# A change to a kernel

A Trainium2 kernel in raw Bass. Each change is traced through the code before it is run; then its result is given, and at the end why.

## The inputs

From the reference program:

~~~python
D_MODEL = 1024
BATCH = 1
SEQ = 2048
DEPTH = 1
CHUNK = 64
RET_HEADS = 4
RET_DK = 128
RET_DV = 128
GDN_HEADS = 4
GDN_DK = 128
GDN_DV = 128
CONV_WIDTH = 4
D_FF = 4 * D_MODEL
ROPE_BASE = 10000.0
NORM_EPS = 1e-6
RET_QK_W = RET_HEADS * RET_DK
RET_W = RET_HEADS * RET_DV
GDN_QK_W = GDN_HEADS * GDN_DK
GDN_W = GDN_HEADS * GDN_DV
MIX_W = RET_W + GDN_W
CONV_CH = 2 * GDN_QK_W + GDN_W
D_IN = 2 * RET_QK_W + 2 * RET_W + 2 * GDN_QK_W + 2 * GDN_W + 2 * GDN_HEADS
N_MOD = 6
kernel_name = "hybrid_retention_gdn_adaln_block"
_drawn_inputs = setup_inputs
def setup_inputs(seed: int = 0) -> dict:
    key = jax.random.key(seed)
    ks = jax.random.split(key, 20)
    f32 = jnp.float32
    nrm = lambda k, shape, s: jax.random.normal(k, shape, f32) * s
    dt = jnp.exp(jax.random.uniform(ks[7], (DEPTH, GDN_HEADS), f32, np.log(1e-3), np.log(1e-1)))
    return {
        "x": nrm(ks[0], (BATCH, SEQ, D_MODEL), 1.0),
        "c": nrm(ks[1], (BATCH, D_MODEL), 1.0),
        "ada_w": nrm(ks[2], (DEPTH, D_MODEL, N_MOD * D_MODEL), 0.5 * D_MODEL ** -0.5),
        "ada_b": nrm(ks[3], (DEPTH, N_MOD * D_MODEL), 0.02),
        "norm_mix_w": 1.0 + nrm(ks[4], (DEPTH, D_MODEL), 0.02),
        "w_in": nrm(ks[5], (DEPTH, D_MODEL, D_IN), D_MODEL ** -0.5),
        "conv_w": nrm(ks[6], (DEPTH, CONV_WIDTH, CONV_CH), CONV_WIDTH ** -0.5),
        "a_log": jnp.log(jax.random.uniform(ks[8], (DEPTH, GDN_HEADS), f32, 1.0, 16.0)),
        "dt_bias": dt + jnp.log(-jnp.expm1(-dt)),
        "ret_norm_w": 1.0 + nrm(ks[9], (DEPTH, RET_W), 0.02),
        "gdn_norm_w": 1.0 + nrm(ks[10], (DEPTH, GDN_DV), 0.02),
        "w_out": nrm(ks[11], (DEPTH, MIX_W, D_MODEL), MIX_W ** -0.5),
        "norm_mlp_w": 1.0 + nrm(ks[12], (DEPTH, D_MODEL), 0.02),
        "w_ff1": nrm(ks[13], (DEPTH, D_MODEL, D_FF), D_MODEL ** -0.5),
        "w_ff2": nrm(ks[14], (DEPTH, D_FF, D_MODEL), D_FF ** -0.5),
        "norm_final_w": 1.0 + nrm(ks[15], (D_MODEL,), 0.02),
    }
def setup_inputs(seed=0):
    import zlib
    import numpy as np
    out = dict(_drawn_inputs(seed))
    spreads = {}
    factors = {'norm_mix_w': 8.0,
     'a_log': 2.884,
     'ret_norm_w': 28.47,
     'gdn_norm_w': 27.304,
     'norm_mlp_w': 21.592,
     'norm_final_w': 7.884}
    for name, (base, spread) in spreads.items():
        noise = np.random.default_rng([zlib.crc32(name.encode()), seed]).standard_normal(out[name].shape)
        drawn = base * np.exp(spread * noise) if base else spread * noise
        out[name] = __import__('jax').numpy.asarray(drawn.astype(out[name].dtype))
    for name, factor in factors.items():
        out[name] = (out[name] * factor).astype(out[name].dtype)
    return out
~~~

## The kernel

This version passes the check below. Parts that the changes do not touch are left out, as marked.

~~~python
from contextlib import ExitStack
import numpy as np
import concourse.bass as bass
from concourse import mybir
ACT = mybir.ActivationFunctionType
ALU = mybir.AluOpType
AX = mybir.AxisListType
F32 = mybir.dt.float32
F32R = mybir.dt.float32r
P = 128
D = 1024
SEQ = 2048
NT = 512
NB = SEQ // NT
KT = D // P
HEADS = 4
# ... lines 17 to 21 left out
DK = 128
TAPS = 4
HIST = TAPS - 1
UNIT = 8
GK, GQ, GV, RK, RQ, RV, RG, GZ = range(UNIT)
FFG = 4
NG = FF // P // FFG
NRAW = 2
HALVES = 4
LEVELS = 7
SLOTS = 64
PAR_MASK = 32
PAR = PAR_MASK + P
(C_RETW, C_GDNW, C_QDEC, C_KDEC, C_SDEC) = range(12, 17)
GSTEPS = 19
RING = 4
PROJ, OUT, FF1, FF2 = range(4)
def dense_plan():
# ... lines 40 to 45 left out
    for n in range(UNITS + 1):
# ... lines 47 to 50 left out
        elif n == UNITS:
            new = [(OUT, b - 1, j, 0) for j in range(KT)]
            one, two = zip(*[ff(b - 1, g) for g in range(NG)])
# ... lines 54 to 58 left out
        elif u == 0:
            o = [(OUT, b - 1, j, 0) for j in range(KT)]
            one, two = ff(b - 1, 0)
            new = p[0:4] + o + p[4:8] + one + two
            per = [3] * SLOTS
        elif u < HEADS - 1:
            new = []
            for g in (2 * u - 1, 2 * u):
                one, two = ff(b - 1, g)
                at = 0 if g % 2 else 4
# ... lines 69 to 84 left out
TILES, WINDOWS = dense_plan()
TILE_AT = {t: g for g, t in enumerate(TILES)}
def steps(n, s):
    first, per = WINDOWS[n]
    at = first + sum(per[:s])
# ... lines 90 to 97 left out
GROUP_OF, TAKEN = [], []
for _tile in TILES:
    GROUP_OF.append(len(TAKEN))
    _kind, _b, _x, _y = _tile
    if _kind == PROJ:
        TAKEN.append(("proj_evac", UNIT * _b + _x + 1))
    elif _kind == OUT:
        TAKEN.append(("out_evac", KT * _b + _x + 1))
    elif _kind == FF1:
        TAKEN.append(("ff1_evac", NG * FFG * _b + FFG * _x + _y + 1))
    else:
        TAKEN.append(("ff2_evac", 2 * NG * FFG * _b + 2 * FFG * _x + 2 * _y + 1))
# ... lines 110 to 115 stand in the diff
RING_AT = {}
for _b in range(NB):
    if _b + 1 < NB:
# ... lines 119 to 123 left out
RING_USES = sorted(RING_AT, key=RING_AT.get)
def ring_free(at):
    kind, b, j = RING_USES[at]
    if kind == "sq":
        return "sq_ready", KT * NORM["h", b] + j + 1
    if kind == "xn":
        return "xn_ready", KT * SPLIT["h", b] + j + 1
    return "ms_lo", (2 * HEADS - 1) * b + j + 1
# ... lines 132 to 140 stand in the diff
front_start conv_steps tanh_k tanh_q tanh_v tanh_rg tanh_gz y_k y_q y_v y_rg y_gz
swap_k swap_q rot_cos_k rot_sin_k rot_cos_q rot_sin_q rot_k rot_q
# ... lines 143 to 146 left out
negc_ready gfac gvar rvar silu_v mod_steps gates_done kd_ready ks_out r_ready tr_out vnew_ready upd_out g_state o2_out
ro_steps rsq rpow ro_t go_steps gsq gpow go_t
mix_r mix_g mix_l mr_kept mg_kept ring0 ring1 ring2 ring3 ms_hi ms_lo
o_ready o_dma0 o_dma1 o_dma2 o_dma3 x1_in x1_lo_in x1_hi_in
""".split()
def build(nc, xT, w_all, w_gate, ada_w, c_col, ada_b, norms, par, masks, cos, sin, gate_par, out):
    ctx = ExitStack()
    with ctx:
        def sb(name, shape, dt=F32):
# ... lines 156 to 163 stand in the diff
        hid = sb("hid", [P, 2, FFG, NT], F32R)
        ffs = sb("ffs", [P, 2, NT])
        ffr = sb("ffr", [P, NT])
        xr = sb("xr", [P, RING, NT])
        late_hidden = nc.sbuf_tensor("hid_late", [P, 2, FFG, NT], F32R)
        hid_late = late_hidden.__enter__()
        late_hidden.__exit__(None, None, None)
        mixing = sb("mixing", [P, 16, NT])
        (yk, sqk, sqq, gs, LT, orr, th, swp,
         yq, yv, knat, kT, vnat, Dm, attn, og) = (mixing[:, i, :] for i in range(16))
        T, U, X, Lm, bD = yk, yv, sqk, sqq, gs
# ... lines 175 to 182 left out
        io = sb("io", [P, 4, NT])
        row1 = sb("row1", [P, NT])
        cs = sb("cs", [P, 2, NT])
        consts = sb("consts", [P, 4, P])
        lmask = sb("lmask", [P, LEVELS, P])
        para = sb("para", [P, HEADS, PAR])
        gb = sb("gb", [P, 2, HEADS, 2 * SUB])
        states = sb("states", [P, 2, HEADS, P])
        hist = sb("hist", [P, HEADS, 3 * HIST])
# ... lines 192 to 197 stand in the diff
        mod = ab[:, 0:48]
        A1, B1, GA, A2, B2, GM, WF = (ab[:, 48 + i * KT:48 + (i + 1) * KT] for i in range(7))
        ccol = ab[:, 104:112]
        adab = ab[:, 112:160]
        nrm = small[:, 0:24]
# ... lines 203 to 213 left out
        scol = small[:, 208:216]
        acc = ctx.enter_context(nc.psum_tensor("acc", [P, 2, 512], F32))
        pm = ctx.enter_context(nc.psum_tensor("pm", [P, 6, 512], F32))
        bA, bB, bC, bD_, bE, bF = (pm[:, i, :] for i in range(6))
# ... lines 218 to 236 left out
        sqrow, dg = row1[:, :], io[:, 2, :]
        gateT = io[:, 3, :]
# ... lines 239 to 251 stand in the diff
            return hid_late if b == NB - 1 and g % 2 else hid
        def ring_in(key):
            at = RING_AT[key]
            return RINGSEM[at % RING], 16 * (at // RING + 1), xr[:, at % RING, :]
        @block.sync
        def _(e):
            e.dma_start(ab[:, 104:112], c_col).then_inc(S["mod_par_in"], 16)
            e.dma_start(ab[:, 112:160], ada_b).then_inc(S["mod_par_in"], 16)
            e.dma_start(nrm, norms).then_inc(S["mod_par_in"], 16)
            e.dma_start(gpar, gate_par).then_inc(S["mod_par_in"], 16)
            e.dma_start(consts[:, :, :], masks[:, 0:4, :]).then_inc(S["const_in"], 16)
            e.dma_start(wg[:, :, :], w_gate).then_inc(S["const_in"], 16)
            def load(g):
# ... lines 265 to 287 stand in the diff
                g, k = divmod(d, KT)
                kind, b, i, y = TILES[g]
                half = k // 4
                local = 2 * g + half
# ... lines 292 to 295 left out
                if kind == FF2:
                    first, last = k % 4 == 0, k % 4 == 3
                    group += half
                if first and group >= 2:
                    name, count = TAKEN[group - 2]
# ... lines 301 to 308 stand in the diff
                        e.wait_ge(S["ms_lo"], (2 * HEADS - 1) * b + k + 1)
                    elif i == 0:
                        e.wait_ge(S["mix_l"], 2 * (b + 1))
# ... lines 312 to 318 stand in the diff
                        e.wait_ge(S["hid_lo"], NG * FFG * b + FFG * i + k + 1)
                bank = acc[:, group % 2, :]
                slot = local % HALVES
                at = k % 4
                whi = w2[:, 0, slot, at * P:(at + 1) * P]
                wlo = w2[:, 1, slot, at * P:(at + 1) * P]
                e.matmul(bank, whi, x[:, 0, :], start=first, stop=False)
                e.matmul(bank, whi, x[:, 1, :], start=False, stop=False)
# ... lines 327 to 329 left out
            def column_sums(n, bank):
                e.wait_ge(S["sq_added"], (KT - 1) * (n + 1))
                for t in range(SUB):
                    m = e.matmul(bank[:, 2 * t:2 * t + 2], sub(sqrow, t), ones[:, 0:2], start=True, stop=True)
                m.then_inc(S["colsum_ready"], 1)
            def row_everywhere(n, bank):
# ... lines 336 to 342 stand in the diff
                    m = e.matmul(bank[0:8, :], wgs[:, 0, k, :], hT[:, 1, k, :], start=False, stop=k == KT - 1)
                m.then_inc(S["gate_rows"], 1)
            def gate_columns(m, bank):
                e.wait_ge(S["gate_copied"], m + 1)
                turn(bank, gateT).then_inc(S["gate_out"], 1)
            def four(bank, lhs, rhs):
# ... lines 349 to 355 left out
            def mix(n, s):
                u = n % HEADS
                if s == 8:
                    e.wait_ge(S["gstrict"], n + 1)
                    for t in range(SUB):
                        m = e.matmul(sub(bA, t), sub(gs, t), upper, start=True, stop=True)
                    m.then_inc(S["d_out"], 1)
                    for j, mask in enumerate((upper, strict, ones)):
                        m = e.matmul(bB[:, 4 * j:4 * j + 4], mask, decay_of(n), start=True, stop=True)
                    m.then_inc(S["gc_out"], 1)
# ... lines 366 to 371 stand in the diff
                        e.wait_ge(S["row_kept"], count)
                    turn(bC, rot[:, 0, :])
                    turn(bD_, pr[:, RV - RK, :]).then_inc(S["rt_out"], 1)
                if s == 11:
# ... lines 376 to 382 left out
                    turn(bB, yv).then_inc(S["gt_out"], 1)
                if s == 13:
                    e.wait_ge(S["rot_q"], n + 1)
                    e.wait_ge(S["d_exp"], n + 1)
                    four(bA, rot[:, 0, :], rot[:, 1, :]).then_inc(S["s_out"], 1)
# ... lines 388 to 396 left out
                if s in (16, 19, 23, 27):
                    t = (16, 19, 23, 27).index(s)
                    e.wait_ge(S["r_state"], SUB * n + t)
                    e.matmul(sub(bC, t), sub(rot[:, 1, :], t), s_ret(n), start=True, stop=True).then_inc(S["r_cross"], 1)
# ... lines 401 to 418 left out
                if 24 <= s <= 44 and s % 4 == 0:
# ... lines 420 to 426 left out
                    if l < LEVELS - 1:
                        four(bB, U, X).then_inc(S["y_out"], 1)
                    else:
                        four(bF, X, U).then_inc(S["y_out"], 1)
                if s == 36:
                    e.wait_ge(S["ro_steps"], 6 * n + 6)
                    turn(bC, orr).then_inc(S["ro_t"], 1)
                if s in range(46, 62, 4):
# ... lines 435 to 438 left out
                    e.matmul(sub(bB, t), sub(kT, t), s_gdn(n), start=True, stop=True).then_inc(S["ks_out"], 1)
# ... lines 440 to 444 left out
                if s in range(49, 65, 4):
                    t = (s - 49) // 4
                    e.wait_ge(S["vnew_ready"], SUB * n + t + 1)
                    if t == 0:
                        e.wait_ge(S["kd_ready"], n + 1)
                        e.wait_ge(S["ro_steps"], 6 * n + 6)
                        if u == 0 and n:
                            e.wait_ge(S["xn_ready"], KT * (SPLIT["m", n // HEADS - 1] + 1))
# ... lines 453 to 455 left out
                    e.matmul(sub(bA, t), sub(attn, t), rv_[:, 1, :], start=True, stop=True).then_inc(S["o2_out"], 1)
            def turned_out(n):
# ... lines 458 to 480 stand in the diff
            for n in range(UNITS + 1):
                b, u = n // HEADS, n % HEADS
                for s in range(SLOTS):
# ... lines 484 to 501 left out
                    if u == 2 and b + 1 < NB:
                        if s == 40:
                            e.wait_ge(S["mix_r"], n + 1)
                            column_sums(NORM["h", b + 1], bC)
                        if s == 43:
                            row_everywhere(NORM["h", b + 1], bC)
                    if u == 3 and b + 1 < NB:
                        if s == 29:
                            e.wait_ge(S["ro_steps"], 6 * n + 2)
# ... lines 511 to 516 stand in the diff
        def _(e):
            def hi(local):
                tile = local // 2
                e.wait_ge(RAWSEM[tile % NRAW], 16 * (tile // NRAW + 1))
                if local >= HALVES:
                    e.wait_ge(S["w_used"], local - HALVES + 1)
                e.activation(w2[:, 0, local % HALVES, :], raw[:, tile % NRAW, local % 2 * NT:(local % 2 + 1) * NT],
                             ACT.Copy).then_inc(S["w_hi"], 1)
            def square(n, j, x):
                kind, b = NORMS[n]
                if j == 0 and n:
                    e.wait_ge(S["colsum_ready"], n)
                    before, at = NORMS[n - 1]
                    if before == "f":
                        e.wait_ge(S["o_ready"], KT * (at + 1))
                    else:
                        e.wait_ge(S["xn_ready"], KT * (SPLIT[before, at] + 1))
# ... lines 534 to 537 left out
                    e.wait_ge(S["sq_added"], (KT - 1) * n + j - 2)
                dst = sqrow if j == 0 else io[:, j % 2, :]
                e.activation(dst, x, ACT.Square).then_inc(S["sq_ready"], 1)
# ... lines 541 to 547 stand in the diff
                e.activation(dst[:, 0, j, :], io[:, 2 + j % 2, :], ACT.Copy).then_inc(S["h_hi"], 1)
            def next_h(b, j):
                if j == 0:
                    e.wait_ge(S["w_used"], used((PROJ, HEADS * b - 1, UNIT - 1, 0)))
                modulated(SPLIT["h", b], hT, A1, B1, j)
# ... lines 553 to 558 stand in the diff
                e.activation(gu, gu, ACT.Exp, scale=-1.0).then_inc(S["gate_exp"], 1)
                e.activation(gbt, gbt, ACT.Exp, scale=-1.0).then_inc(S["gate_exp"], 1)
            def evac(g):
                _, n, i, _ = TILES[g]
# ... lines 563 to 608 left out
            def ring_load(kind, b, j):
                key = (kind, b, j)
                at = RING_AT[key]
                if at >= RING:
                    name, count = ring_free(at - RING)
                    e.wait_ge(S[name], count)
# ... lines 615 to 621 left out
                    e.dma_start(dst, mixed_kept[b, j]).then_inc(sem, 16)
                else:
                    e.dma_start(dst, xT[b, :, j, :]).then_inc(sem, 16)
# ... lines 625 to 630 stand in the diff
            def front(m, s):
                if s == 41:
                    e.wait_ge(S["proj_evac"], UNIT * m + RK + 1)
                    e.wait_ge(S["rot_q"], m)
                    e.wait_ge(S["r_upd"], m)
                    e.activation(swp[0:64, :], pr[64:128, 0, :], ACT.Copy).then_inc(S["swap_k"], 1)
                    e.activation(swp[64:128, :], pr[0:64, 0, :], ACT.Copy).then_inc(S["swap_k"], 1)
                if s == 44:
                    e.wait_ge(S["conv_steps"], 12 * m + 4)
                    e.activation(tanh_at[GV], conv_at[GV], ACT.Tanh, scale=0.5).then_inc(S["tanh_v"], 1)
                if s == 47:
                    e.wait_ge(S["proj_evac"], UNIT * m + RQ + 1)
                    e.wait_ge(S["rot_k"], m + 1)
                    e.activation(swp[0:64, :], pr[64:128, 1, :], ACT.Copy).then_inc(S["swap_q"], 1)
                    e.activation(swp[64:128, :], pr[0:64, 1, :], ACT.Copy).then_inc(S["swap_q"], 1)
                if s == 48:
                    e.wait_ge(S["conv_steps"], 12 * m + 8)
                    e.wait_ge(S["y_out"], (LEVELS - 1) * m)
                    e.activation(tanh_at[GQ], conv_at[GQ], ACT.Tanh, scale=0.5).then_inc(S["tanh_q"], 1)
                if s == 53:
                    e.wait_ge(S["conv_steps"], 12 * m + 12)
                    e.wait_ge(S["mr_kept"], 16 * m)
                    e.activation(tanh_at[GK], conv_at[GK], ACT.Tanh, scale=0.5).then_inc(S["tanh_k"], 1)
            def mix(n, s):
                u = n % HEADS
                if s == 8:
                    e.wait_ge(S["d_out"], n + 1)
                    e.activation(Dm, bA, ACT.Exp).then_inc(S["d_exp"], 1)
# ... lines 659 to 682 left out
                if 22 <= s <= 42 and s % 4 == 2:
                    l = (s - 22) // 4 + 1
                    if l > 1:
                        e.wait_ge(S["y_out"], (LEVELS - 1) * n + l - 1)
                        e.wait_ge(S["t_turned"], (LEVELS - 2) * n + l - 1)
                        e.activation(U, bF, ACT.Copy).then_inc(S["u_turned"], 1)
                    e.wait_ge(S["x_out"], (LEVELS - 1) * n + l)
                    e.activation(X, bE, ACT.Copy).then_inc(S["x_ready"], 1)
# ... lines 691 to 693 left out
                if s == 38:
                    e.wait_ge(S["mix_r"], n + 1)
                    e.dma_start(mixed_kept[n // HEADS, u], ymix).then_inc(S["mr_kept"], 16)
                if s in range(47, 63, 4):
# ... lines 698 to 701 left out
                    e.activation(rv_[:, 1, :], sub(bE, t), ACT.Copy,
                                 scale=beta_of(n)[:, t:t + 1]).then_inc(S["vnew_ready"], 1)
# ... lines 704 to 707 left out
            e.activation(scol, ccol, ACT.Exp, scale=-1.0).then_inc(S["silu_c"], 1)
            e.activation(negA, gpar[:, 0:4], ACT.Exp).then_inc(S["silu_c"], 1)
            e.wait_ge(S["const_in"], 32)
            e.activation(wgs[:, 0, :, :], wg[:, :, :], ACT.Copy).then_inc(S["wg_split"], 1)
# ... lines 712 to 733 stand in the diff
                    for d in steps(n, s):
                        dense(d)
# ... lines 736 to 741 left out
                    if u == 0 and b >= 2 and s in (7, 8, 9):
                        for j in {7: (0, 1, 2, 3), 8: (4, 5), 9: (6, 7)}[s]:
                            e.wait_ge(S["o_ready"], KT * (b - 2) + j + 1)
                            e.dma_start(out[b - 2, :, j, :], io[:, j % 4, :]).then_inc(OSEM[j % 4], 16)
                            if j == 3:
                                e.dma_start(x1[:, 0:4, :], xT[b - 1, :, 0:4, :]).then_inc(S["x1_lo_in"], 16)
                            if j == 7:
                                e.dma_start(x1[:, 4:8, :], xT[b - 1, :, 4:8, :]).then_inc(S["x1_hi_in"], 16)
# ... lines 750 to 752 left out
                    if u == 2 and b + 1 < NB:
# ... lines 754 to 756 left out
                        if 10 <= s < 10 + 3 * KT and (s - 10) % 3 == 0:
                            j = (s - 10) // 3
                            sem, count, x = ring_in(("sq", b + 1, j))
                            e.wait_ge(sem, count)
# ... lines 761 to 773 left out
                    if u == 3:
                        if s == 0 and b + 1 < NB:
# ... lines 776 to 781 left out
                            e.dma_start(cs[:, 0, :], cos[b + 1]).then_inc(S["cs_in"], 16)
                            e.dma_start(cs[:, 1, :], sin[b + 1]).then_inc(S["cs_in"], 16)
                        if b and b + 1 < NB and s < 4:
# ... lines 785 to 790 stand in the diff
                            mixed_high(b, s - 54)
                        if 57 <= s < 60:
# ... lines 793 to 795 left out
            for j in range(KT):
                e.wait_ge(S["o_ready"], KT * (NB - 1) + j + 1)
                e.dma_start(out[NB - 1, :, j, :], io[:, j % 4, :]).then_inc(OSEM[j % 4], 16)
# ... lines 799 to 801 left out
        def _(e):
            one = 1.0
            def scaled_sums(n, bank):
                e.wait_ge(S["colsum_ready"], n + 1)
                e.tensor_scalar(ms, bank[:, 0:2 * SUB:2], 1.0 / D, EPS, ALU.mult, ALU.add).then_inc(S["ms_ready"], 1)
# ... lines 807 to 809 left out
            def add_square(n, j):
# ... lines 811 to 813 left out
                e.tensor_tensor(sqrow, sqrow, io[:, j % 2, :], ALU.add).then_inc(S["sq_added"], 1)
            def normed(hn, row, j, x):
                if j >= 2:
                    e.wait_ge(S["hf_ready"], KT * hn + j - 1)
                e.tensor_tensor(io[:, j % 2, :], x, row, ALU.mult).then_inc(S["xn_ready"], 1)
            def next_normed(b, j):
                if j == 0:
                    e.wait_ge(S["row_kept"], KEPT["h", b])
                sem, count, x = ring_in(("xn", b, j))
# ... lines 823 to 892 left out
            def front(m, s):
                u = m % HEADS
                if s == 39:
                    e.wait_ge(S["proj_evac"], UNIT * m + 3)
                    e.wait_ge(S["conv_steps"], 12 * m)
                    h3 = hist[:, u, :].rearrange("p (a c) -> p a c", a=3)
                    e.tensor_scalar(pg[:, :, 0:HIST], h3, one, None, ALU.mult).then_inc(S["front_start"], 1)
                    e.wait_ge(S["front_start"], 2 * m + 1)
                    e.tensor_scalar(h3, pg[:, :, NT:NT + HIST], one, None, ALU.mult).then_inc(S["front_start"], 1)
                    e.wait_ge(S["front_start"], 2 * m + 2)
                    conv(m, 0, GV, (0, 1))
                if s == 41:
                    conv(m, 0, GV, (2, 3))
                if s == 42:
                    e.wait_ge(S["lvl_mask"], (LEVELS - 1) * m)
                    conv(m, 1, GQ, (0, 1))
                if s == 43:
                    conv(m, 1, GQ, (2, 3))
                    e.wait_ge(S["cs_in"], 32 + 32 * (m // HEADS))
                if s == 45:
                    rotate(m, 0, S["swap_k"], S["rot_sin_k"], S["rot_cos_k"], S["rot_k"])
                if s == 47:
                    e.wait_ge(S["x_out"], (LEVELS - 1) * m)
                    conv(m, 2, GK, (0, 1))
                if s == 51:
                    conv(m, 2, GK, (2, 3))
                if s == 52:
                    rotate(m, 1, S["swap_q"], S["rot_sin_q"], S["rot_cos_q"], S["rot_q"])
                if s == 55:
                    twice_silu(S["tanh_k"], m, yk, tanh_at[GK], conv_at[GK], S["y_k"])
# ... lines 923 to 1056 left out
            def dense(d):
# ... lines 1058 to 1079 left out
                if kind == FF2 and k % 4 == 3:
# ... lines 1081 to 1087 left out
                    e.scalar_tensor_tensor(out=x1[:, o, :], in0=acc[:, (GROUP_OF[g] + k // 4) % 2, :],
                                           scalar=GM[:, o:o + 1], in1=x1[:, o, :], op0=ALU.mult,
                                           op1=ALU.add).then_inc(S["ff2_evac"], 1)
                    if i == NG - 1 and o >= 2:
                        add_square(NORM["f", b], o - 1)
            e.memset(mhalf, -0.5).then_inc(S["host_consts"], 1)
            e.memset(states[:, :, :, :], 0.0).then_inc(S["host_consts"], 1)
            e.memset(hist[:, :, :], 0.0).then_inc(S["host_consts"], 1)
            e.wait_ge(S["silu_c"], 2)
            e.wait_ge(S["mod_par_in"], 64)
            e.tensor_scalar(negA, negA, -1.0, None, ALU.mult).then_inc(S["silu_v"], 1)
            e.tensor_scalar(scol, scol, one, None, ALU.add).then_inc(S["silu_v"], 1)
# ... lines 1100 to 1130 stand in the diff
            scaled_sums(0, bB)
# ... lines 1132 to 1155 stand in the diff
            e.wait_ge(S["lmask_in"], 16)
            twice_silu(S["tanh_q"], 0, yq, tanh_at[GQ], conv_at[GQ], S["y_q"])
            twice_silu(S["tanh_v"], 0, yv, tanh_at[GV], conv_at[GV], S["y_v"])
            for n in range(UNITS + 1):
                b, u = n // HEADS, n % HEADS
                for s in range(SLOTS):
# ... lines 1162 to 1180 left out
                    if u == 0 and b >= 2 and s in (8, 9):
                        for j in (4, 5) if s == 8 else (6, 7):
# ... lines 1183 to 1188 stand in the diff
                            add_square(m, KT - 1)
                        if s == 34:
# ... lines 1191 to 1213 left out
                    if u == 3 and b + 1 < NB:
                        if b == 0 and s == 0:
                            for j in range(2, KT):
# ... lines 1217 to 1222 stand in the diff
                            gates(b + 1, 2 * (s - 31), bD_)
                            gates(b + 1, 2 * (s - 31) + 1, bD_)
            f = NORM["f", NB - 1]
            add_square(f, KT - 1)
            scaled_sums(f, bC)
            diagonal(f)
            keep_row(f, bC)
# ... lines 1230 to 1232 left out
        def _(e):
            def lo(local):
                tile = local // 2
                e.wait_ge(S["w_hi"], local + 1)
                e.tensor_tensor(w2[:, 1, local % HALVES, :], raw[:, tile % NRAW, local % 2 * NT:(local % 2 + 1) * NT],
                                w2[:, 0, local % HALVES, :].bitcast(F32), ALU.subtract).then_inc(S["w_lo"], 1)
# ... lines 1239 to 1241 left out
            def low_part(hn, dst, j):
                e.wait_ge(S["h_hi"], KT * hn + j + 1)
                e.tensor_tensor(dst[:, 1, j, :], io[:, 2 + j % 2, :], dst[:, 0, j, :].bitcast(F32),
                                ALU.subtract).then_inc(S["h_lo"], 1)
            def hidden_low(b, g, i):
                e.wait_ge(S["hid_hi"], NG * FFG * b + FFG * g + i + 1)
                e.tensor_tensor(hidden(b, g)[:, 1, i, :], ffs[:, i % 2, :], hidden(b, g)[:, 0, i, :].bitcast(F32),
                                ALU.subtract).then_inc(S["hid_lo"], 1)
# ... lines 1250 to 1259 left out
            def front(m, s):
                if s == 40:
                    e.wait_ge(S["r_cross"], SUB * m)
                    e.wait_ge(S["proj_evac"], UNIT * m + RK + 1)
                    e.wait_ge(S["cs_in"], 32 + 32 * (m // HEADS))
                    e.tensor_tensor(rot[:, 0, :], pr[:, 0, :], cs[:, 0, :], ALU.mult).then_inc(S["rot_cos_k"], 1)
                if s == 42:
                    e.wait_ge(S["proj_evac"], UNIT * m + RQ + 1)
                    e.tensor_tensor(rot[:, 1, :], pr[:, 1, :], cs[:, 0, :], ALU.mult).then_inc(S["rot_cos_q"], 1)
                if s == 57:
                    e.wait_ge(S["gates_done"], m // HEADS + 1)
                    e.wait_ge(S["lt_ready"], m)
                    e.tensor_tensor(by_sub(gs), over_subs(strict), over_tokens(decay_of(m)), ALU.mult).then_inc(S["gstrict"], 1)
            def mix(n, s):
# ... lines 1274 to 1285 left out
                if 18 <= s <= 38 and s % 4 == 2:
# ... lines 1287 to 1289 left out
                    else:
                        e.wait_ge(S["x_out"], (LEVELS - 1) * n + l - 1)
                    e.tensor_tensor(by_sub(Lm), by_sub(LT), over_subs(lmask[:, l, :]), ALU.mult).then_inc(S["lvl_mask"], 1)
# ... lines 1293 to 1303 left out
            e.wait_ge(S["lmask_in"], 16)
            e.wait_ge(S["host_consts"], 3)
# ... lines 1306 to 1319 stand in the diff
                    for d in steps(n, s):
                        dense(d)
# ... lines 1322 to 1351 left out
def constants():
    r = np.arange(P)
    f = np.float32
    masks = np.zeros((P, 4 + LEVELS, P), f)
# ... lines 1356 to 1365 left out
    cos, sin = np.cos(ang).T, np.sin(ang).T
    cos = np.concatenate([cos, cos]).astype(f).reshape(P, NB, NT).transpose(1, 0, 2)
    sin = np.concatenate([-sin, sin]).astype(f).reshape(P, NB, NT).transpose(1, 0, 2)
    par = np.zeros((P, HEADS, PAR), f)
    s, c = r[:, None], r[None, :]
    for h in range(HEADS):
        lg = np.log(1.0 - 2.0 ** (-5.0 - h))
        scale = DK ** -0.5
# ... lines 1374 to 1379 left out
def layout(x, c, ada_w, ada_b, norm_mix_w, w_in, conv_w, a_log, dt_bias, ret_norm_w, gdn_norm_w, w_out,
           norm_mlp_w, w_ff1, w_ff2, norm_final_w):
    masks, cos, sin, par = constants()
    def cols(v):
# ... lines 1384 to 1389 left out
    for u in range(HEADS):
        for i in range(UNIT):
            at = first[i] + u * P
# ... lines 1393 to 1395 left out
    for g in range(NG):
        for i in range(FFG):
            at = (g * FFG + i) * P
            stream.append(tile(w1[:, at:at + P]))
        rows = w2[g * FFG * P:(g + 1) * FFG * P].reshape(FFG, P, KT, P)
        for i in range(FFG):
            part = rows[:, :, 2 * i:2 * i + 2, :]
# ... lines 1403 to 1405 left out
        for slot, which in ((GK, 1), (GQ, 0), (GV, 2)):
# ... lines 1407 to 1438 left out
~~~

## The check

Each version is built for the chip and then run in the instruction-level simulator with its race detector on. The run must end, and the outputs must be finite and agree with the reference within bounds. A version can fail by a data race, a semaphore race, a deadlock, NaN or inf, wrong values, a read of memory that it has not written, or a refusal by the build. The simulator fills memory that was never written with NaN and refuses most reads of bytes that still belong to an earlier tile. The race detector takes semaphore waits and drains, with what follows from them, as order. Queue order serves between TensorE's matmuls and transposes, except in the row-tile case below; on another engine it does not order a compute instruction's write after an earlier compute instruction's read, whatever the distance. It also counts as data races, when nothing orders them, two engines on one PSUM bank and 32-partition quadrant, reads included; two matmuls from different row tiles of one tiling mode into one bank and quadrant; and two Pool instructions in which different Q7 cores both read or both write the same 16 partitions, the cores being counted from each operand's start partition. A wait on an engine's compute instruction covers its earlier compute instructions. Most reads of SBUF or PSUM bytes last written under another tensor's name are refused, padding included.

## Change 1, to the kernel above

~~~diff
--- before.py
+++ after.py
@@ -110,6 +110,8 @@
         TAKEN.append(("ff2_evac", 2 * NG * FFG * _b + 2 * FFG * _x + 2 * _y + 2))
 NORMS = [("h", 0), ("h", 1), ("m", 0), ("h", 2), ("f", 0), ("m", 1), ("h", 3), ("f", 1), ("m", 2), ("f", 2), ("m", 3),
          ("f", 3)]
+LATE_ADA = 2 * KT
+ADA_SLOTS = (6, 10, 21, 25, 29, 33, 37, 41)
 NORM = {x: i for i, x in enumerate(NORMS)}
 SPLIT = {x: i for i, x in enumerate(x for x in NORMS if x[0] != "f")}
 KEPT = {x: i + 1 for i, x in enumerate(x for x in NORMS[1:] if x[0] != "m")}
@@ -132,9 +134,9 @@
 SEMAPHORES = """
 const_in lmask_in cs_in par_in mod_par_in host_consts
 raw0 raw1 w_hi w_lo w_used
-ada0 ada1 ada2 ada3 silu_c ada_sums mod_cols mod_ready
+ada0 ada1 ada2 ada3 silu_c ada_parts ada_sums mod_used mod_cols mod_ready
 sq_ready sq_added colsum_ready ms_ready rstd_ready diag_ready row_ready row_kept xn_ready
-hf_ready h_hi h_lo
+hf_ready h_hi h_lo h0_even h0_odd
 first_mask t_turned u_turned nq_ready
 wg_split gate_rows gate_copied gate_out gate_steps gate_exp
 proj_evac out_evac ff1_relu ff1_evac hid_hi hid_lo ff2_evac
@@ -156,8 +158,11 @@
             return ctx.enter_context(nc.sbuf_tensor(name, shape, dt))
         S = {n: ctx.enter_context(nc.semaphore(n)) for n in SEMAPHORES}
         mixed_kept = nc.dram_tensor("mixed_kept", (NB, 2 * HEADS, P, NT), F32, kind="Internal").ap()
+        late_ada = nc.sbuf_tensor("ada_late", [P, 4, 4 * NT], F32)
+        ada_late = late_ada.__enter__()
+        late_ada.__exit__(None, None, None)
+        mT = sb("mT", [P, 2, KT, NT], F32R)
         hT = sb("hT", [P, 2, KT, NT], F32R)
-        mT = sb("mT", [P, 2, KT, NT], F32R)
         w2 = sb("w2", [P, 2, HALVES, 4 * P], F32R)
         raw = sb("raw", [P, NRAW, KT * P])
         x1 = sb("x1", [P, KT, NT])
@@ -192,6 +197,7 @@
         rv_ = sb("rvv", [P, 2, P])
         small = sb("small", [P, 256])
         ab = sb("ab", [P, 48 + 7 * KT + 8 + 48])
+        silu2 = sb("silu2", [P, KT, 2])
         wg = sb("wg", [P, KT, 8])
         wgs = sb("wgs", [P, 2, KT, 8], F32R)
         ident, ones, upper, strict = (consts[:, i, :] for i in range(4))
@@ -239,13 +245,15 @@
         RAWSEM = (S["raw0"], S["raw1"])
         RINGSEM = (S["ring0"], S["ring1"], S["ring2"], S["ring3"])
         ADASEM = (S["ada0"], S["ada1"], S["ada2"], S["ada3"])
-        ada_at = [k % 4 for k in range(KT)] + [k % 3 for k in range(2 * KT)]
-        ada_turn = [ada_at[:k].count(ada_at[k]) for k in range(3 * KT)]
         OSEM = (S["o_dma0"], S["o_dma1"], S["o_dma2"], S["o_dma3"])
         def ada_slot(k):
-            at = 4 * ada_at[k]
-            return mixing[:, at:at + 4, :].rearrange("p a n -> p (a n)")
-        ada_acc = [x.rearrange("p a n -> p (a n)") for x in (io[:, :, :], x1[:, 0:4, :], x1[:, 4:8, :])]
+            if k < KT:
+                return mixing[:, 4 * (k % 4):4 * (k % 4) + 4, :].rearrange("p a n -> p (a n)")
+            return ada_late[:, k % 4, :]
+        def ada_acc(g):
+            return x1[:, 4 * (g - 1):4 * g, :].rearrange("p a n -> p (a n)")
+        def split_count(hn, j):
+            return KT * (hn - 1) + j + 1
         def used(tile):
             return 2 * TILE_AT[tile] + 2
         def hidden(b, g):
@@ -265,23 +273,30 @@
                 if g >= NRAW:
                     e.wait_ge(S["w_lo"], 2 * (g - NRAW) + 2)
                 e.dma_start(raw[:, g % NRAW, :], w_all[weight_index(TILES[g])]).then_inc(RAWSEM[g % NRAW], 16)
-            for k in range(3 * KT):
-                if ada_turn[k]:
-                    before = max(j for j in range(k) if ada_at[j] == ada_at[k])
-                    e.wait_ge(S["ada_sums"], before + 1)
-                e.dma_start(ada_slot(k), ada_w[k // KT, k % KT]).then_inc(ADASEM[ada_at[k]], 16)
-                if k == 3:
-                    load(0)
-                    load(1)
-                    e.dma_start(x1[:, :, :], xT[0]).then_inc(S["x1_in"], 16)
-                    e.dma_start(lmask[:, :, :], masks[:, 4:4 + LEVELS, :]).then_inc(S["lmask_in"], 16)
-                    e.dma_start(para[:, :, :], par).then_inc(S["par_in"], 16)
-                    e.dma_start(cs[:, 0, :], cos[0]).then_inc(S["cs_in"], 16)
-                    e.dma_start(cs[:, 1, :], sin[0]).then_inc(S["cs_in"], 16)
-                if k in (10, 13, 16, 19):
-                    load(2 + (k - 10) // 3)
-            for g in range(6, len(TILES)):
+            def ada_load(k):
+                e.dma_start(ada_slot(k), ada_w[k // KT, k % KT]).then_inc(ADASEM[k % 4], 16)
+            ada_load(0)
+            ada_load(1)
+            e.dma_start(x1[:, :, :], xT[0]).then_inc(S["x1_in"], 16)
+            ada_load(2)
+            ada_load(3)
+            load(0)
+            load(1)
+            for k in range(4, KT):
+                e.wait_ge(S["mod_used"], k - 3)
+                ada_load(k)
+            e.dma_start(para[:, :, :], par).then_inc(S["par_in"], 16)
+            e.dma_start(lmask[:, :, :], masks[:, 4:4 + LEVELS, :]).then_inc(S["lmask_in"], 16)
+            e.dma_start(cs[:, 0, :], cos[0]).then_inc(S["cs_in"], 16)
+            e.dma_start(cs[:, 1, :], sin[0]).then_inc(S["cs_in"], 16)
+            for k in range(KT, KT + 4):
+                ada_load(k)
+            for g in range(NRAW, len(TILES)):
                 load(g)
+                window, i = divmod(g - UNIT - 6, UNIT)
+                if 0 <= window < 3 and i < 4:
+                    e.wait_ge(S["ada_sums"], 4 * window + i + 1)
+                    ada_load(KT + 4 + 4 * window + i)
         @block.tensor
         def _(e):
             def dense(d):
@@ -301,8 +316,10 @@
                     e.wait_ge(S[name], count)
                 if kind == PROJ:
                     x = hT[:, :, k, :]
-                    if i == 0 and b % HEADS == 0:
-                        e.wait_ge(S["h_lo"], KT * SPLIT["h", b // HEADS] + k + 1)
+                    if i == 0 and b == 0:
+                        e.wait_ge(S["h0_odd"] if k % 2 else S["h0_even"], k // 2 + 1)
+                    elif i == 0 and b % HEADS == 0:
+                        e.wait_ge(S["h_lo"], split_count(SPLIT["h", b // HEADS], k))
                 elif kind == OUT:
                     x = mT[:, :, k, :]
                     if i == 0 and k < KT - 1:
@@ -312,7 +329,7 @@
                 elif kind == FF1:
                     x = mT[:, :, k, :]
                     if i == 0 and y == 0:
-                        e.wait_ge(S["h_lo"], KT * SPLIT["m", b] + k + 1)
+                        e.wait_ge(S["h_lo"], split_count(SPLIT["m", b], k))
                 else:
                     x = hidden(b, i)[:, :, k % 4, :]
                     if y == 0 and half == 0:
@@ -336,7 +353,8 @@
                 e.wait_ge(S["diag_ready"], n + 1)
                 e.matmul(bank, ones, dg, start=True, stop=True).then_inc(S["row_ready"], 1)
             def gate_rows(b, bank):
-                e.wait_ge(S["h_lo"], KT * (SPLIT["h", b] + 1))
+                if b:
+                    e.wait_ge(S["h_lo"], split_count(SPLIT["h", b], KT - 1))
                 for k in range(KT):
                     e.matmul(bank[0:8, :], wgs[:, 0, k, :], hT[:, 0, k, :], start=k == 0, stop=False)
                     e.matmul(bank[0:8, :], wgs[:, 1, k, :], hT[:, 0, k, :], start=False, stop=False)
@@ -366,6 +384,8 @@
                 if s == 9:
                     e.wait_ge(S["rot_k"], n + 1)
                     e.wait_ge(S["mix_r"], n)
+                    if n == HEADS:
+                        e.wait_ge(S["mod_steps"], 4)
                     kept = [KEPT[x] for x in (("h", n // HEADS + 1),) if u == 3 and x in KEPT]
                     kept += [KEPT[x] for x in (("f", n // HEADS - 2),) if u == 0 and x in KEPT]
                     for count in kept:
@@ -458,23 +478,32 @@
                 e.wait_ge(S["go_steps"], 6 * n + 6)
                 turn(bE, og).then_inc(S["go_t"], 1)
             def mod_columns(g, bank):
-                e.wait_ge(S["ada_sums"], KT * (g + 1))
+                e.wait_ge(S["ada_sums"], KT * g)
                 for j in range(16):
-                    m = e.matmul(bank[:, 2 * (16 * g + j):2 * (16 * g + j) + 2], ada_acc[g][:, j * P:(j + 1) * P],
-                                 ones[:, 0:2], start=True, stop=True)
+                    at = 2 * (16 * g + j)
+                    m = e.matmul(bank[:, at:at + 2], ada_acc(g)[:, j * P:(j + 1) * P], ones[:, 0:2], start=True, stop=True)
                 m.then_inc(S["mod_cols"], 1)
+            def mod_direct(k, bank):
+                e.wait_ge(ADASEM[k % 4], 16 * (k // 4 + 1))
+                for j in range(16):
+                    m = e.matmul(bank[:, 2 * j:2 * j + 2], ada_slot(k)[:, j * P:(j + 1) * P], silu2[:, k, :],
+                                 start=k == 0 and j == 0, stop=k == KT - 1)
+                m.then_inc(S["mod_used"], 1)
             e.wait_ge(S["const_in"], 32)
-            mod_columns(0, bC)
-            column_sums(0, bB)
-            row_everywhere(0, bA)
-            e.wait_ge(S["wg_split"], 2)
-            gate_rows(0, bF)
-            gate_columns(0, bF)
+            e.wait_ge(S["silu_v"], 4)
+            for k in range(KT):
+                mod_direct(k, bC)
+                if k == 5:
+                    column_sums(0, bB)
+                if k == 6:
+                    row_everywhere(0, bA)
             for d in range(UNIT * KT):
                 dense(d)
-            mod_columns(1, bC)
-            mod_columns(2, bC)
-            e.wait_ge(S["mod_ready"], 2)
+                if d == KT - 1:
+                    e.wait_ge(S["wg_split"], 2)
+                    gate_rows(0, bF)
+                if d == 2 * KT - 1:
+                    gate_columns(0, bF)
             e.wait_ge(S["par_in"], 16)
             e.wait_ge(S["lmask_in"], 16)
             e.wait_ge(S["host_consts"], 3)
@@ -511,6 +540,11 @@
                             gate_rows(b + 1, bD_)
                         if s == 31:
                             gate_columns(b + 1, bD_)
+                        if b == 0 and s == 42:
+                            e.wait_ge(S["mix_r"], n + 1)
+                            mod_columns(1, bC)
+                        if b == 0 and s == 44:
+                            mod_columns(2, bC)
             column_sums(NORM["f", NB - 1], bC)
             row_everywhere(NORM["f", NB - 1], bC)
         @block.scalar
@@ -541,7 +575,7 @@
             def modulated(hn, dst, A, B, j):
                 e.wait_ge(S["xn_ready"], KT * hn + j + 1)
                 if j >= 2:
-                    e.wait_ge(S["h_lo"], KT * hn + j - 1)
+                    e.wait_ge(S["h_lo"], split_count(hn, j - 2))
                 e.activation(io[:, 2 + j % 2, :], io[:, j % 2, :], ACT.Identity, scale=A[:, j:j + 1],
                              bias=B[:, j:j + 1]).then_inc(S["hf_ready"], 1)
                 e.wait_ge(S["hf_ready"], KT * hn + j + 1)
@@ -553,6 +587,8 @@
             def h_for_mlp(b, j):
                 if j == 0:
                     e.wait_ge(S["w_used"], used((OUT, b, KT - 1, 0)))
+                if j == 0 and b == 0:
+                    e.wait_ge(S["mod_ready"], 2)
                 modulated(SPLIT["m", b], mT, A2, B2, j)
             def gate_exps(m):
                 e.wait_ge(S["gate_steps"], GSTEPS * m + 3)
@@ -625,6 +661,8 @@
             def mixed_high(b, j):
                 if j == 0 and b:
                     e.wait_ge(S["w_used"], used((FF1, b - 1, NG - 1, FFG - 1)))
+                elif j == 0:
+                    e.wait_ge(S["ada_sums"], LATE_ADA)
                 sem, count, x = ring_in(("mix", b, j))
                 e.wait_ge(sem, count)
                 e.activation(mT[:, 0, j, :], x, ACT.Copy).then_inc(S["ms_hi"], 1)
@@ -712,22 +750,21 @@
             for h in range(3):
                 hi(h)
             e.wait_ge(S["x1_in"], 16)
-            e.wait_ge(S["mod_cols"], 1)
             for j in range(KT):
                 square(0, j, x1[:, j, :])
             e.wait_ge(S["mod_ready"], 1)
             for j in range(KT):
-                modulated(0, hT, A1, B1, j)
+                e.wait_ge(S["xn_ready"], j + 1)
+                e.activation(hT[:, 0, j, :], x1[:, j, :], ACT.Identity, scale=A1[:, j:j + 1],
+                             bias=B1[:, j:j + 1]).then_inc(S["h_hi"], 1)
             for i in range(UNIT):
                 hi(2 * i + 3)
                 hi(2 * i + 4)
                 evac(i)
-                if i == 0:
+                if i == 1:
                     gate_exps(0)
-            e.wait_ge(S["mod_cols"], 3)
-            e.dma_start(x1[:, :, :], xT[0]).then_inc(S["x1_in"], 16)
-            for s in range(SLOTS):
-                front(0, s)
+                for s in {3: range(47), 5: range(47, SLOTS)}.get(i, ()):
+                    front(0, s)
             for n in range(UNITS + 1):
                 b, u = n // HEADS, n % HEADS
                 for s in range(SLOTS):
@@ -785,6 +822,9 @@
                             next_h(b + 1, 4 + s)
                         if s == 33 and b + 1 < NB:
                             gate_exps(b + 1)
+                        if b == 0 and s == 50:
+                            e.wait_ge(S["mod_cols"], 2)
+                            e.dma_start(x1[:, :, :], xT[0]).then_inc(S["x1_in"], 16)
                         if 44 <= s < 48:
                             ring_load("mix", b, s - 44)
                         if 54 <= s < 58:
@@ -1100,31 +1140,42 @@
             e.wait_ge(S["silu_v"], 2)
             e.reciprocal(scol, scol).then_inc(S["silu_v"], 1)
             e.wait_ge(S["silu_v"], 3)
-            e.tensor_tensor(scol, scol, ccol, ALU.mult).then_inc(S["silu_v"], 1)
+            e.tensor_tensor(silu2[:, :, :], scol.unsqueeze(2).to_broadcast([P, KT, 2]),
+                            ccol.unsqueeze(2).to_broadcast([P, KT, 2]), ALU.mult).then_inc(S["silu_v"], 1)
+            def ada_sum(part):
+                k, half = divmod(part, 2)
+                g, j = 1 + k // KT, k % KT
+                cols = slice(half * 2 * NT, (half + 1) * 2 * NT)
+                if half == 0:
+                    e.wait_ge(ADASEM[k % 4], 16 * ((KT + k) // 4 + 1))
+                acc_half = ada_acc(g)[:, cols]
+                piece = ada_slot(KT + k)[:, cols]
+                if j == 0:
+                    ins = e.tensor_scalar(acc_half, piece, silu2[:, j, 0:1], None, ALU.mult)
+                else:
+                    e.wait_ge(S["ada_parts"], part - 1)
+                    ins = e.scalar_tensor_tensor(out=acc_half, in0=piece, scalar=silu2[:, j, 0:1], in1=acc_half,
+                                                 op0=ALU.mult, op1=ALU.add)
+                ins.then_inc(S["ada_parts"], 1)
+                if half:
+                    e.wait_ge(S["ada_parts"], part + 1)
+                    e.sem_inc(S["ada_sums"], 1)
+            def late_mods():
+                e.wait_ge(S["mod_cols"], 2)
+                e.tensor_tensor(mod[:, 16:48], bC[:, 32:96:2], adab[:, 16:48], ALU.add).then_inc(S["mod_steps"], 1)
+                e.wait_ge(S["mod_steps"], 4)
+                e.tensor_copy(GA, mod[:, 16:24]).then_inc(S["mod_steps"], 1)
+                e.tensor_copy(B2, mod[:, 24:32]).then_inc(S["mod_steps"], 1)
+                e.tensor_copy(GM, mod[:, 40:48]).then_inc(S["mod_steps"], 1)
+                e.tensor_copy(WF, nrm[:, 16:24]).then_inc(S["mod_steps"], 1)
+                e.scalar_tensor_tensor(out=A2, in0=mod[:, 32:40], scalar=one, in1=nrm[:, 8:16], op0=ALU.add,
+                                       op1=ALU.mult).then_inc(S["mod_steps"], 1)
+                e.wait_ge(S["mod_steps"], 9)
+                e.sem_inc(S["mod_ready"], 1)
+            e.wait_ge(S["host_consts"], 3)
             e.wait_ge(S["silu_v"], 4)
-            def ada_sum(g):
-                for j in range(KT):
-                    k = KT * g + j
-                    e.wait_ge(ADASEM[ada_at[k]], 16 * (ada_turn[k] + 1))
-                    if j == 0:
-                        ins = e.tensor_scalar(ada_acc[g], ada_slot(k), scol[:, 0:1], None, ALU.mult)
-                    else:
-                        e.wait_ge(S["ada_sums"], k)
-                        ins = e.scalar_tensor_tensor(out=ada_acc[g], in0=ada_slot(k), scalar=scol[:, j:j + 1],
-                                                     in1=ada_acc[g], op0=ALU.mult, op1=ALU.add)
-                    ins.then_inc(S["ada_sums"], 1)
-            ada_sum(0)
-            e.wait_ge(S["mod_cols"], 1)
-            e.tensor_tensor(mod[:, 0:16], bC[:, 0:32:2], adab[:, 0:16], ALU.add).then_inc(S["mod_steps"], 1)
-            e.wait_ge(S["mod_steps"], 1)
-            e.tensor_copy(B1, mod[:, 0:8]).then_inc(S["mod_steps"], 1)
-            e.scalar_tensor_tensor(out=A1, in0=mod[:, 8:16], scalar=one, in1=nrm[:, 0:8], op0=ALU.add,
-                                   op1=ALU.mult).then_inc(S["mod_steps"], 1)
-            e.wait_ge(S["mod_steps"], 3)
-            e.wait_ge(S["host_consts"], 3)
             e.wait_ge(S["wg_split"], 1)
             e.tensor_tensor(wgs[:, 1, :, :], wg[:, :, :], wgs[:, 0, :, :].bitcast(F32), ALU.subtract).then_inc(S["wg_split"], 1)
-            e.sem_inc(S["mod_ready"], 1)
             e.wait_ge(S["x1_in"], 16)
             for j in range(1, KT):
                 add_square(0, j)
@@ -1132,24 +1183,30 @@
             diagonal(0)
             e.wait_ge(S["row_ready"], 1)
             for j in range(KT):
-                normed(0, bA, j, x1[:, j, :])
+                e.tensor_tensor(x1[:, j, :], x1[:, j, :], bA, ALU.mult).then_inc(S["xn_ready"], 1)
+            e.wait_ge(S["mod_used"], KT)
+            e.tensor_tensor(mod[:, 0:16], bC[:, 0:32:2], adab[:, 0:16], ALU.add).then_inc(S["mod_steps"], 1)
+            e.wait_ge(S["mod_steps"], 1)
+            e.tensor_copy(B1, mod[:, 0:8]).then_inc(S["mod_steps"], 1)
+            e.scalar_tensor_tensor(out=A1, in0=mod[:, 8:16], scalar=one, in1=nrm[:, 0:8], op0=ALU.add,
+                                   op1=ALU.mult).then_inc(S["mod_steps"], 1)
+            e.wait_ge(S["mod_steps"], 3)
+            e.sem_inc(S["mod_ready"], 1)
             e.wait_ge(S["xn_ready"], KT)
+            for j in range(KT):
+                if j >= 4:
+                    e.wait_ge(S["h0_odd"] if j % 2 else S["h0_even"], j // 2 - 1)
+                e.tensor_scalar(io[:, j % 4, :], x1[:, j, :], A1[:, j:j + 1], B1[:, j:j + 1], ALU.mult,
+                                ALU.add).then_inc(S["hf_ready"], 1)
+                if j % 2:
+                    e.wait_ge(S["h_hi"], j + 1)
+                    e.wait_ge(S["hf_ready"], j + 1)
+                    e.tensor_tensor(hT[:, 1, j, :], io[:, j % 4, :], hT[:, 0, j, :].bitcast(F32),
+                                    ALU.subtract).then_inc(S["h0_odd"], 1)
+            e.wait_ge(S["h0_odd"], KT // 2)
             gates_copy(0, bF)
             for k in range(GSTEPS + 1):
                 gates(0, k, bF)
-            ada_sum(1)
-            ada_sum(2)
-            e.wait_ge(S["mod_cols"], 3)
-            e.tensor_tensor(mod[:, 16:48], bC[:, 32:96:2], adab[:, 16:48], ALU.add).then_inc(S["mod_steps"], 1)
-            e.wait_ge(S["mod_steps"], 4)
-            e.tensor_copy(GA, mod[:, 16:24]).then_inc(S["mod_steps"], 1)
-            e.tensor_copy(B2, mod[:, 24:32]).then_inc(S["mod_steps"], 1)
-            e.tensor_copy(GM, mod[:, 40:48]).then_inc(S["mod_steps"], 1)
-            e.tensor_copy(WF, nrm[:, 16:24]).then_inc(S["mod_steps"], 1)
-            e.scalar_tensor_tensor(out=A2, in0=mod[:, 32:40], scalar=one, in1=nrm[:, 8:16], op0=ALU.add,
-                                   op1=ALU.mult).then_inc(S["mod_steps"], 1)
-            e.wait_ge(S["mod_steps"], 9)
-            e.sem_inc(S["mod_ready"], 1)
             e.wait_ge(S["par_in"], 16)
             for s in range(SLOTS):
                 front(0, s)
@@ -1183,6 +1240,8 @@
                             out_tile(b - 2, j)
                     if n + 1 < UNITS:
                         front(n + 1, s)
+                    if b == 0 and s in ADA_SLOTS:
+                        ada_sum(len(ADA_SLOTS) * n + ADA_SLOTS.index(s))
                     if u == 0 and b >= 1:
                         m = NORM["m", b - 1]
                         if s == 33:
@@ -1217,6 +1276,8 @@
                                 next_normed(b + 1, j)
                         if b and s < 4:
                             next_normed(b + 1, 4 + s)
+                        if b == 0 and s == SLOTS - 1:
+                            late_mods()
                         if s == 30:
                             gates_copy(b + 1, bD_)
                         if 31 <= s <= 40:
@@ -1306,14 +1367,16 @@
             for h in range(3):
                 lo(h)
             rms_power(0)
-            for j in range(KT):
-                low_part(0, hT, j)
+            for j in range(0, KT, 2):
+                e.wait_ge(S["h_hi"], j + 1)
+                e.wait_ge(S["hf_ready"], j + 1)
+                e.tensor_tensor(hT[:, 1, j, :], io[:, j % 4, :], hT[:, 0, j, :].bitcast(F32),
+                                ALU.subtract).then_inc(S["h0_even"], 1)
             for i in range(UNIT):
                 lo(2 * i + 3)
                 lo(2 * i + 4)
-            e.wait_ge(S["mod_ready"], 2)
-            for s in range(SLOTS):
-                front(0, s)
+                for s in {5: range(42), 6: range(42, 57), 7: range(57, SLOTS)}.get(i, ()):
+                    front(0, s)
             for n in range(UNITS + 1):
                 b, u = n // HEADS, n % HEADS
                 for s in range(SLOTS):
~~~

### Trace

1. The diff in order:
- Constants: LATE_ADA=16 and eight ADA_SLOTS.
- Semaphores: ada_parts, mod_used, h0_even, h0_odd.
- SBUF: ada_late is laid under mT, mT and hT swap places, and silu2 is new.
- Helpers: ada_slot, ada_acc and split_count.
- Sync queue: ada loads reordered, 4 slots on ada0..ada3.
- PE: first-block waits, gate_rows, a mod_steps wait at n=4, mod_direct into bC, late mod_columns.
- ACT: direct hT high parts, front(0) interleaved, x1 reload at n=3.
- DVE: silu2, ada_sum in halves, late_mods, in-place x1 norm, odd low parts.
- Pool: even low parts, front(0) interleaved.

2. ada_late. It is [P,4,2048] fp32, or 32768 bytes per partition; mT is 2*8*512*4 = 32768. It therefore overlays mT exactly. The first mT write, `mixed_high(0, 0)`, waits `ada_sums` >= 16, after every late slot has been read. mT is rewritten under its own name before its reads, so the overlay closes. silu2 adds 64 bytes.

3. mod_direct in PSUM. `start=k == 0 and j == 0` clears bC's bits once. For k=0, j=1..15, the bits are clear and each matmul overwrites; for k=1..7, each accumulates. The Trainium skill's PSUM page states this idiom: `first_mm` only on the first matmul in the bank, with disjoint columns. The interleaved column_sums and row_everywhere use bB and bA. DVE reads bC after `mod_used` >= 8. The values close.

4. Late ada sums. Part p runs at n=p//8, so 32 parts fill n=0..3, two per tile. Part 0 waits ada0 >= 48, a middle one (k=7, ada3) waits 64, and the last (k=15, ada3) waits 96. Part 2 rewrites the columns of part 0 after `ada_parts` >= 1. `ada_sums` rises after `ada_parts` >= part+1, covering both halves. Load 12+4w+i waits `ada_sums` >= 4w+i+1, the previous user of slot i. These accesses are ordered.

5. Does writing the accumulators over x1 meet old readers? ACT's last x1 read is covered by DVE's wait `h_hi` >= 8 at j=7; DVE's own is covered by `hf_ready` >= 8. The xT reload waits `mod_cols` >= 2. No gap there.

6. io reuse at startup. At j=4, DVE waits `h0_even` >= 1; at j=5, `h0_odd` >= 1; at j=7, `h0_odd` >= 2. Each matches the reader of j-4. gates_copy writes io[:,3] after `h0_odd` >= 4. The old dg in io[:,2] was read before `row_ready`. Split counts shift by one block: hn=1, j=2 waits `h_lo` >= 1, and Pool no longer raises h_lo for block 0, so the arithmetic agrees.

7. Can startup deadlock? ACT at i=3 runs front up to s=46, and s=44 needs conv steps, which follow the gates; gate_exps was issued at i=1. At i=5, ACT s=47 needs rot_k, whose cosine part is Pool s=40, issued after lo(14); hi(14) precedes it on ACT. ACT s=53 needs conv_steps 12, from DVE s=51, before the DVE q rotation that needs Pool at i=6. No cycle shows. The sync queue waits `ada_sums` 1..4 after loads 14..17, met at s=10, 25, 33 and 41 of n=0, while tile 15 belongs to the end of that window. That is workable as far as printed lines show.

8. bC late. mod_columns(1) waits `mix_r` n+1 at n=3, s=42. late_mods reads after `mod_cols` 2, and PE waits `mod_steps` >= 4 before turning into bC at n=4, s=9. Some lines using bC are left out; the printed ones are ordered.

9. The early ada semaphores need the same care. Load k increments ADASEM[k%4]:
- ada0: k=0 gives 16, k=4 gives 32, k=8 gives 48.
- Load 4 waits `mod_used` >= 1, so mod_direct(0) has already passed ada0 >= 16. That pair is safe.
- Load 7, the last of its loop, waits `mod_used` >= 4, which proves mod_direct(3) only.
- Then come par, lmask and two cs DMAs with no wait, and `for k in range(KT, KT + 4): ada_load(k)`, also with no wait.

Can load 8 be in flight with load 4? Nothing on the queue requires ada0 >= 32 or `mod_used` >= 5 before load 8 is issued. ada_late has no earlier user, so no data dependence forces it either.

10. The consumer is `e.wait_ge(ADASEM[k % 4], 16 * (k // 4 + 1))` at k=4: ada0 >= 32. With ada0 at 16, the missing 16 can come from load 4, from load 8, or from a mixture. Does queue order close it? The Trainium skill's DMA page says completion is not FIFO per issuing engine, and warns that two DMAs in flight sharing one semaphore let a wait pass before the first has landed. So the order of issue does not close it. Pairs 5/9, 6/10 and 7/11 on ada1, ada2 and ada3 have the same form: load 11 follows load 7 with only four other DMAs between.

11. Is this matched by an earlier safe form? The removed loop waited `ada_sums` for the slot's previous user before every reuse, which also proved that the previous increment had been consumed. Moving k>=8 to separate memory dropped that wait while keeping the semaphores. Later loads 12..23 retain it through `ada_sums`. const_in, mod_par_in and the first cs_in pair are waited only at full totals, so they differ from this case.

12. Ranking. The allocation, PSUM accumulation and startup order hold on the printed lines. The unordered increments of loads 4 and 8 against the wait ada0 >= 32 exist on every run, early in the kernel. The consequent possible read of a slot not yet landed stems from the same wait. The forecast is a report of a semaphore race on the ada semaphores.

Verdict before the run: it fails with a semaphore race (chance of passing: 13 in 100).

### Result

The version failed with a semaphore race.

~~~text
SemaphoreRace: SP (I-77) increments semaphore 111:ada0 from 32 to 48 and is not ordered after PE (I-1006)'s wait for it >= 32, which can be met by SP (I-66) (incremented it to 32) and also by this update: on hardware the wait may pass after either.
~~~

## Trying a fix

Steps 9 and 10 found it: SP's I-66 is load 4 (ada0 to 32), I-77 is load 8 (32 to 48), and PE's I-1006 is the `mod_direct(4)` wait. Loads 9 to 11 repeat the slip. Each needs its `mod_used` wait, which keeps four semaphores and separate slots.

~~~diff
--- before.py
+++ after.py
@@ -291,4 +291,5 @@
             e.dma_start(cs[:, 1, :], sin[0]).then_inc(S["cs_in"], 16)
             for k in range(KT, KT + 4):
+                e.wait_ge(S["mod_used"], k - 3)
                 ada_load(k)
             for g in range(NRAW, len(TILES)):
~~~

Load 8 now waits `mod_used` >= 5, raised only after PE passed ada0 >= 32; loads 9 to 11 wait for 6, 7 and 8 likewise. Reaching 8 needs x1, consts and the statistics, whose DMAs are issued earlier, so no cycle appears. Tiles from 2 on queue behind these waits, but PE uses them only after `mod_direct(7)`. DVE waits ada0 >= 48 before load 12. A second fault in the large rewrite, possibly in left-out lines, remains the main risk. Chance of passing: 80 in 100.

The patched version stopped with an error in the simulator.

~~~text
RuntimeError: I-1069: start=False matmul into pm outside an open accumulation group in that PSUM bank (none started, already stopped, or the data belongs to another group): missing start=True?
~~~

### A second try, on top of the first

The semaphore race is gone, and a fault that it hid now shows. The first patch put four waits ahead of PE's instructions, so the wait numbered I-1006 moves to about I-1010. Three passes of 16 matmuls, the column sums and the row matmul follow, so I-1069 lies at the head of `mod_direct(7)`, at `j` 0 or 1, depending on whether I-1006 names the wait or its matmul. Only this pass has `stop=k == KT - 1` true. `start` is true once, at `k` 0, `j` 0, so all 16 column pairs form one group in bC. The stop at `j` 0 ends it, and `j` 1 accumulates with none open. The change's `stop` expression is at fault. It must be true once, on the last matmul. A start per `j` would instead clear the other pairs' bits.

~~~diff
--- before.py
+++ after.py
@@ -489,5 +489,5 @@
                 for j in range(16):
                     m = e.matmul(bank[:, 2 * j:2 * j + 2], ada_slot(k)[:, j * P:(j + 1) * P], silu2[:, k, :],
-                                 start=k == 0 and j == 0, stop=k == KT - 1)
+                                 start=k == 0 and j == 0, stop=k == KT - 1 and j == 15)
                 m.then_inc(S["mod_used"], 1)
             e.wait_ge(S["const_in"], 32)
~~~

The group in bC now opens at `k` 0, `j` 0 and closes at `k` 7, `j` 15, with nothing else printed writing bC between. The same values accumulate, and `mod_used` still rises with the last matmul, before DVE reads. The remaining risks are that the simulator keeps groups by region and objects to the earlier pairs, that the row matmul in bA played a part, or that the unexecuted rest hides another fault. Chance of passing: 77 in 100.

The patched version passed the check.

The patched version passed; it was not run on a chip. The `mod_used` wait cures the race; loads 8 to 11, and the tiles queued behind them, now come after it. The `stop` edit corrects how the group in bC is marked for the simulator; by the Trainium skill's PSUM page, `last_mm` changes nothing on trn2, so for a chip that second edit only quiets the check.

## Why change 1 failed

The deciding rule: an increment that a `wait_ge` did not count is safe if ordered after that wait, or after the increments that it counted; load 8's increment of ada0 was ordered after neither. Before the change, each slot reuse waited for `ada_sums` of `before + 1`, which followed the previous wait on that semaphore.

The second fault has its own rule, the simulator's, which the second message gives: for matmuls written as these are, one with `start=False` needs an accumulation group open in its PSUM bank. A stop therefore belongs on the last matmul of a group that shares one start.

A chip could be harmed by the race. As step 10 says, completion is not FIFO per issuing engine, and two DMAs in flight on one semaphore let a wait pass before the first has landed. PE could then multiply stale bytes of the slot; not run.

The trace in hindsight. The forecast was right, with the right cause; steps 9 and 10 decided it. Step 10 has one false count: "with only four other DMAs between" loads 7 and 11. There are seven: par, lmask, two cs, and loads 8, 9 and 10. The finding stands. Step 7 rested partly on the left-out tile plan, and step 8 on left-out users of bC. The race report names only ada0; the same form on ada1, ada2 and ada3 follows from the code. Step 3 followed the start flag and the bits but not the `stop` flag, and so missed the fault that the race hid; step 12 repeated that the PSUM accumulation holds on the printed lines, which the simulator refused. Its accumulation in bC did hold once the stop was moved: the patched version keeps that form and agrees with the reference.

To carry over. When DMA loads move to a fresh buffer and lose their slot-reuse wait but keep their semaphore, check that each further increment is ordered after the previous threshold's wait, or after the increments which that wait counted, since free memory does not order the counter. Where many matmuls share one start in a PSUM bank, check that the stop too comes once, on the last.
